# A change to a kernel

A Trainium2 kernel in Tile for eight cores. Each change is traced through the code before it is run; then its result is given, and at the end why.

## The inputs

From the reference program:

~~~python
D_MODEL = 1024
BATCH = 1
SEQ = 512
DEPTH = 2
MEM_LEN = 256
MIX_WIDTH = D_MODEL
A_WIDTH = MIX_WIDTH // 2
HGRN_HEAD_DIM = 128
HGRN_HEADS = A_WIDTH // HGRN_HEAD_DIM
HGRN_CHUNK = 64
B_WIDTH = MIX_WIDTH - A_WIDTH
CONV_WIDTH = 31
C_WIDTH = MIX_WIDTH // 2
MOBA_HEAD_DIM = 64
MOBA_HEADS = C_WIDTH // MOBA_HEAD_DIM
MOBA_BLOCK = 256
MOBA_TOPK = 3
MOBA_QCHUNK = 64
D_WIDTH = MIX_WIDTH - C_WIDTH
SGU_CHUNK = 128
SGU_GROUPS = 4
SGU_GROUP_DIM = D_WIDTH // SGU_GROUPS
XA_HEADS = 4
XA_HEAD_DIM = D_MODEL // XA_HEADS
FFN_HIDDEN = ((-(-8 * D_MODEL // 3) + 255) // 256) * 256
EVEN_IN = 4 * A_WIDTH + 2 * B_WIDTH
ODD_IN = 3 * C_WIDTH + 2 * D_WIDTH
N_EVEN = (DEPTH + 1) // 2
N_ODD = DEPTH // 2
EPS = 1e-6
kernel_name = 'hybrid_hgrn2_conv_moba_sgu_trunk'
_first_inputs = setup_float32
_narrow_inputs = setup_float32
~~~

The reference program's inputs, by name, type and shape, before any split over the cores:

~~~text
x: bfloat16 [1, 512, 1024]
mem: bfloat16 [1, 256, 1024]
norm_mix: bfloat16 [2, 1024]
norm_xattn: bfloat16 [2, 1024]
norm_ffn: bfloat16 [2, 1024]
mem_norm: bfloat16 [1024]
final_norm: bfloat16 [1024]
w_in_ab: bfloat16 [1, 1024, 3072]
w_out_ab: bfloat16 [1, 1024, 1024]
hgrn_lower_bounds: bfloat16 [3, 512]
hgrn_out_norm: bfloat16 [1, 512]
conv_dw_w: bfloat16 [1, 31, 512]
conv_dw_b: bfloat16 [1, 512]
conv_ln_g: bfloat16 [1, 512]
conv_ln_b: bfloat16 [1, 512]
w_in_cd: bfloat16 [1, 1024, 2560]
w_out_cd: bfloat16 [1, 1024, 1024]
sgu_ln_g: bfloat16 [1, 512]
sgu_ln_b: bfloat16 [1, 512]
sgu_w: bfloat16 [1, 4, 128, 128]
sgu_b: bfloat16 [1, 4, 128]
xa_wq: bfloat16 [2, 1024, 1024]
xa_wkv: bfloat16 [2, 1024, 2048]
xa_wo: bfloat16 [2, 1024, 1024]
ffn_w_in: bfloat16 [2, 1024, 5632]
ffn_w_out: bfloat16 [2, 2816, 1024]
~~~

## The kernel

This version passes the check below. Parts that the changes do not touch are left out, as marked.

~~~python
import math
from concourse import mybir
import concourse.bass as bass
F32 = mybir.dt.float32
BF = mybir.dt.bfloat16
AF = mybir.ActivationFunctionType
ALU = mybir.AluOpType
AX = mybir.AxisListType
G8 = [list(range(8))]
# ... lines 10 to 16 stand in the diff
def kernel(tc, ins, outs):
    nc = tc.nc
    out = outs[0]
    pid = nc.sync.partition_id()
    h128 = (pid // 2) * 128
    h256 = (pid // 2) * 256
    p64 = pid * 64
# ... lines 24 to 26 left out
    ld = nc.sync.dma_start
    import contextlib
    with contextlib.ExitStack() as es:
        cp = es.enter_context(tc.sbuf_pool(name="consts", bufs=1))
        wp = es.enter_context(tc.sbuf_pool(name="weights", bufs=1))
        bp = es.enter_context(tc.sbuf_pool(name="big", bufs=1))
        tp = es.enter_context(tc.sbuf_pool(name="tmp", bufs=1))
        pm = es.enter_context(tc.psum_pool(name="pmm", bufs=6))
        pt = es.enter_context(tc.psum_pool(name="ptp", bufs=2))
        ET = mybir.EngineType
        es.enter_context(tc.manual_schedule(engines={ET.PE, ET.DVE, ET.Activation, ET.SP}))
        def T(name, dt=F32, n=512):
            if dt == F32:
                return tp.tile([128, 512], F32, tag="fr", name=name, bufs=8)
            return tp.tile([128, 512], BF, tag="br", name=name, bufs=9)
        def mm_ps():
            return pm.tile([128, 512], F32, tag="mm", name="mm")
        def tp_ps():
            return pt.tile([128, 1024], BF, tag="tp", name="tp")
# ... lines 46 to 50 left out
        def after(a, b):
            tc.add_manual_dep(a.ins, b.ins.name, mybir.DependencyInfo(mybir.DependencyClass.Sync, mybir.DependencyReason.DATA), reason="gate")
        def warm(n, w=512):
            if n > 0:
                ps = mm_ps()
                for _ in range(n):
                    nc.tensor.matmul(ps[:, 0:w], wz[:, 0:128], wz[:, 0:w], start=True, stop=True)
        xt = bp.tile([128, 4, 1024], BF, tag="big1", name="xt")
        x_src = ins["x"][0].rearrange("(t p) d -> p t d", p=128)
# ... lines 60 to 66 left out
        rows1 = cp.tile([32, 128], BF, name="rows1")
        nc.vector.memset(rows1[:], 0.0)
        rows2 = cp.tile([64, 128], BF, name="rows2")
        nc.vector.memset(rows2[:], 0.0)
        ones_b = cp.tile([128, 128], BF, name="ones_b")
        nc.gpsimd.memset(ones_b[:], 1.0)
        ident = cp.tile([128, 128], BF, name="ident")
        nc.gpsimd.affine_select(out=ident[:], in_=ones_b[:], pattern=[[-1, 128]], compare_op=ALU.is_equal, fill=0.0, base=0, channel_multiplier=1)
        ld(out=rows1[0:3, :], in_=ins["hgrn_lower_bounds"][:, bass.ds(h128, 128)])
        ld(out=rows1[3:19, 0:64], in_=ins["conv_dw_w"][0, 0:16, bass.ds(p64, 64)])
        ld(out=rows1[3:18, 64:128], in_=ins["conv_dw_w"][0, 16:31, bass.ds(p64, 64)])
        ld(out=rows1[19:20, 64:128], in_=ins["conv_dw_b"][:, bass.ds(p64, 64)])
        ld(out=rows1[20:28, :], in_=ins["mem_norm"].rearrange("(c p) -> c p", p=128))
        W0 = wp.tile([128, 8, 512], BF, tag="Win", name="W0")
        w0s = ins["w_in_ab"][0].rearrange("(c p) n -> p c n", p=128)
        ld(out=W0[:, :, 0:128], in_=w0s[:, :, bass.ds(h128 + 512, 128)])
        memt = tp.tile([128, 1024], BF, name="memt")
        ld(out=memt[:], in_=ins["mem"][0, bass.ds(mh128, 128), :])
        for k, o in ((0, 1024), (1, 2560), (2, 1536), (3, 2048)):
            ld(out=W0[:, :, 256 + 64 * k:320 + 64 * k], in_=w0s[:, :, bass.ds(p64 + o, 64)])
        ld(out=W0[:, :, 128:256], in_=w0s[:, :, bass.ds(h128, 128)])
        def load_kq(l, gate=None):
            w = {}
            w["k"] = wp.tile([128, 8, 256], BF, tag="xk", name="xk", bufs=2)
            d = ld(out=w["k"][:], in_=ins["xa_wkv"][l].rearrange("(c p) n -> p c n", p=128)[:, :, bass.ds(h256, 256)])
            if gate is not None:
                after(d, gate)
            w["q"] = wp.tile([128, 8, 256], BF, tag="xq", name="xq", bufs=2)
            ld(out=w["q"][:], in_=ins["xa_wq"][l].rearrange("(c p) n -> p c n", p=128)[:, :, bass.ds(h256, 256)])
            return w
        def load_v(l, w):
            w["v"] = wp.tile([128, 8, 256], BF, tag="xv", name="xv")
            ld(out=w["v"][:], in_=ins["xa_wkv"][l].rearrange("(c p) n -> p c n", p=128)[:, :, bass.ds(h256 + 1024, 256)])
        def load_xo(l, w):
            w["o"] = wp.tile([128, 2, 1024], BF, tag="xo", name="xo")
            ld(out=w["o"][:], in_=ins["xa_wo"][l, bass.ds(h256, 256), :].rearrange("(t p) n -> p t n", p=128))
        def load_wout(src, gate=None):
            w = wp.tile([128, 8, 1024], BF, tag="WO", name="WO")
            s = src.rearrange("(w r p) n -> w p r n", w=2, r=8)
            for k in range(2):
                a = ld(out=w[k * 64:k * 64 + 64, :, :], in_=s[k])
# ... lines 108 to 113 stand in the diff
            if gate is not None:
                after(d, gate)
            return t
        def load_ffn_out(l, gate=None):
            f = wp.tile([128, 3, 1024], BF, tag="WF", name="WF")
            d = ld(out=f[:, 0:2, :], in_=ins["ffn_w_out"][l, bass.ds(p352, 256), :].rearrange("(t p) n -> p t n", p=128))
            if gate is not None:
                after(d, gate)
            ld(out=f[0:96, 2, :], in_=ins["ffn_w_out"][l, bass.ds(p352 + 256, 96), :])
            return f
        def mid_loads():
            ld(out=rows2[0:16, :], in_=ins["norm_xattn"].rearrange("l (c p) -> (l c) p", p=128))
            ld(out=rows2[16:32, :], in_=ins["norm_ffn"].rearrange("l (c p) -> (l c) p", p=128))
            ld(out=rows2[32:40, 0:64], in_=ins["hgrn_out_norm"][0].rearrange("(c p) -> c p", p=64))
            ld(out=rows2[32:40, 64:128], in_=ins["conv_ln_g"][0].rearrange("(c p) -> c p", p=64))
            ld(out=rows2[40:48, 64:128], in_=ins["conv_ln_b"][0].rearrange("(c p) -> c p", p=64))
            ld(out=rows2[48:49, 64:128], in_=ins["sgu_ln_g"][:, bass.ds(p64, 64)])
        hold = {}
        mid_loads()
        xw = load_kq(0)
        load_v(0, xw)
        load_xo(0, xw)
        WOl = load_wout(ins["w_out_ab"][0])
        xo = cp.tile([128, 512], BF, name="xo_res")
        for hf in range(2):
            ld(out=xo[hf * 64:hf * 64 + 64, :], in_=ins["x"][0, bass.ds(p64, 64), hf * 512:hf * 512 + 512])
        mhalf = cp.tile([128, 8], F32, name="mhalf")
        nc.gpsimd.memset(mhalf[:], -0.5)
        cmask = cp.tile([128, 128], BF, name="cmask")
        nc.gpsimd.affine_select(out=cmask[:], in_=ones_b[:], pattern=[[1, 128]], compare_op=ALU.is_ge, fill=0.0, base=0, channel_multiplier=-1)
        nc.gpsimd.memset(cmask[0:64, 64:128], 0.0)
        CX = cp.tile([128, 528], BF, name="CX")
# ... lines 146 to 156 left out
        bd = cp.tile([128, 64], BF, name="bd")
        nc.gpsimd.memset(bd[0:64, :], 1.0 / 128)
        nc.gpsimd.memset(bd[64:128, :], 1.0 / 512)
        epst = cp.tile([128, 1], F32, name="epst")
# ... lines 161 to 169 left out
        identf = cp.tile([128, 128], F32, name="identf")
# ... lines 171 to 176 left out
        def rsqrt(o, ms):
            return nc.gpsimd.tensor_tensor(out=o, in0=ms, in1=mhalf[0:ms.shape[0], 0:ms.shape[1]], op=ALU.pow)
        cols = cp.tile([128, 64], F32, name="cols")
        gcol = lambda a: cols[:, a:a + 8]
        RBm = cp.tile([128, 128], F32, name="RBm")
        mT = cp.tile([128, 8, 128], BF, name="mT")
        def pre_qT(w, d, ps):
            for c in range(8):
                nc.tensor.transpose(ps[:, c * 128:c * 128 + 128], w["q"][:, c, d * 128:d * 128 + 128], ident[:])
            return ps
        def pre_q(w, d, wqT):
            ps = pre_qT(w, d, tp_ps())
            if d == 0:
                nc.scalar.copy(wqT[:, d, :], ps[:])
            else:
                nc.vector.tensor_copy(wqT[:, d, :], ps[:])
        def pre_kv_mm(w, j):
            ps = mm_ps()
            for d in range(2):
                for c in range(8):
                    nc.tensor.matmul(ps[:, d * 128:d * 128 + 128], w["kv"[j]][:, c, d * 128:d * 128 + 128], mT[:, c, :], start=(c == 0), stop=(c == 7))
            return ps
        def pre_kv_ev(ps, j, kvT):
            nc.vector.tensor_tensor(out=kvT[:, 2 * j:2 * j + 2, :], in0=ps[:, 0:256].rearrange("p (a m) -> p a m", a=2),
                                    in1=RBm[:].unsqueeze(1).to_broadcast([128, 2, 128]), op=ALU.mult)
        def pre_kv(w, j, kvT):
            pre_kv_ev(pre_kv_mm(w, j), j, kvT)
        def pre_A_mm(q, wqT, kvT):
            ps = mm_ps()
            for c4 in range(4):
                c = q * 4 + c4
                for d in range(2):
                    nc.tensor.matmul(ps[:, c4 * 128:c4 * 128 + 128], wqT[:, d, c * 128:c * 128 + 128], kvT[:, d, :], start=(d == 0), stop=(d == 1))
            return ps
        def pre_A_ev(ps, q, l, A):
            nc.vector.tensor_tensor(out=A[:, q * 4:q * 4 + 4, :], in0=ps[:].rearrange("p (c m) -> p c m", c=4),
                                    in1=cols[:, l * 8 + q * 4:4 + l * 8 + q * 4].unsqueeze(2).to_broadcast([128, 4, 128]), op=ALU.mult)
        def pre_A(l, wqT, kvT):
            A = tp.tile([128, 8, 128], BF, tag="Aloc", name="Aloc")
            for q in range(2):
                pre_A_ev(pre_A_mm(q, wqT, kvT), q, l, A)
            return A
        def send_A(A):
            Aall = bp.tile([128, 8, 8, 128], BF, tag="Aall", name="Aall")
            coll(Aall[:], A[:], stream="A", repeat="R p c m -> S p R c m")
            return Aall
        def pre_B_mm(w, kvT):
            pss = []
            for q in range(2):
                ps = mm_ps()
                for d in range(2):
                    nc.tensor.matmul(ps[:], kvT[:, 2 + d, :], w["o"][:, d, q * 512:q * 512 + 512], start=(d == 0), stop=(d == 1))
                pss.append(ps)
            return pss
        def pre_B_ev(pss):
            B = tp.tile([128, 1024], BF, tag="Bloc", name="Bloc")
            nc.scalar.copy(B[:, 0:512], pss[0][:])
            nc.scalar.copy(B[:, 512:1024], pss[1][:])
            return B
        def pre_B(w, kvT):
            return pre_B_ev(pre_B_mm(w, kvT))
        def send_B(B):
            Ball = bp.tile([128, 8, 1024], BF, tag="Ball", name="Ball")
            coll(Ball[:], B[:], stream="B", repeat="R p f -> S p R f")
            return Ball
        warm(8)
        colA = cp.tile([128, 16], F32, name="colA")
# ... lines 244 to 247 left out
        for k in range(2):
            for t in range(4):
                src = xt[:, t, k * 512:k * 512 + 512]
# ... lines 251 to 256 left out
        def proj(W, lo, M, rhs, ps=None, pos=0, cs=range(8)):
# ... lines 258 to 343 left out
        GBx = cp.tile([128, 16, 64], BF, name="GBx")
# ... lines 345 to 354 left out
        wqT = tp.tile([128, 2, 1024], BF, tag="wqT", name="wqT")
        wq_ps = [pre_qT(xw, 0, pm.tile([128, 1024], BF, tag="mm", name="wqp0"))]
# ... lines 357 to 386 left out
        nc.vector.tensor_tensor_scan(out=Ub[:], data0=D0[:], data1=psK[:, 0:448], initial=0.0, op0=ALU.mult, op1=ALU.add)
        q2 = T("q2", BF)
        nc.gpsimd.tensor_tensor(out=q2[:, 64:512].rearrange("p (n t) -> p n t", t=64), in0=qin[:, 64:512].rearrange("p (n t) -> p n t", t=64),
                                in1=ep3[:, 0:7, 63:64].to_broadcast([128, 7, 64]), op=ALU.mult)
        nc.scalar.copy(RBm[:], prm[:, 0:128])
        nc.scalar.copy(wqT[:, 0, :], wq_ps[0][:])
        conv(range(0, 6))
        psA = mm_ps()
        for b in range(4):
            sl = slice(b * 128, b * 128 + 128)
            nc.tensor.matmul(psA[:, sl], kin[:, sl], qin[:, sl], start=True, stop=True)
        attT = T("attT", BF)
        nc.vector.tensor_tensor(out=attT[:].rearrange("p (b t) -> p b t", b=4), in0=psA[:].rearrange("p (b t) -> p b t", b=4),
                                in1=cmask[:].unsqueeze(1).to_broadcast([128, 4, 128]), op=ALU.mult)
        conv(range(6, 16))
        psO = mm_ps()
        U3 = Ub[:].rearrange("p (e n) -> p e n", n=7)
        for b in range(4):
            for h in range(2):
                nc.tensor.matmul(psO[0:64, b * 128:b * 128 + 128], vz[:, 2 * b + h, :], attT[:, b * 128:b * 128 + 128], start=(b == 0 and h == 0), stop=False, skip_group_check=True)
        for n in range(1, 8):
            nc.tensor.matmul(psO[0:64, n * 64:n * 64 + 64], U3[:, :, n - 1], q2[:, n * 64:n * 64 + 64], start=False, stop=(n == 7), skip_group_check=True)
        SA = T("SA", BF)
        tcv = T("tcv")
        nc.scalar.activation(tcv[0:64, :], psC[64:128, :], AF.Identity, bias=cols1[64:128, 19:20], scale=0.5)
        nc.vector.scalar_tensor_tensor(out=SA[64:128, :], in0=psC[0:64, :], scalar=0.5, in1=tcv[0:64, :], op0=ALU.mult, op1=ALU.add)
        nc.scalar.copy(SA[0:64, :], psO[0:64, :])
# ... lines 414 to 416 left out
        o_sg = nc.vector.scalar_tensor_tensor(out=SG[0:64, :], in0=tg[0:64, :], scalar=1.0, in1=ga[0:64, :], op0=ALU.add, op1=ALU.mult)
        xw1 = load_kq(1, o_sg)
        FACT = cp.tile([128, 8, 64], BF, name="FACT")
        coll(FACT[0:64, :, :], SG[0:64, :], stream="g", rearrange="R p (S t) -> S p R t")
        def hl_mm(lhsT, rhs):
            pss = [mm_ps(), mm_ps()]
            def mm(q, lo, hi):
                for c in range(lo, hi):
                    for hf in range(2):
                        nc.tensor.matmul(pss[q][hf * 64:hf * 64 + 64, 0:256], lhsT(c), rhs(c, hf * 512 + q * 256), start=(c == 0), stop=(c == 7))
            return pss, mm
        def stats(h, q, ss):
# ... lines 429 to 435 stand in the diff
            rsqrt(ss[:, 3:4], ss[:, 2:3])
            return ss[:, 3:4]
        def new_ss():
            return tp.tile([128, 8], F32, tag="nst", name="nst", bufs=3)
        def t_piece(h, q, name, gain=None):
            ps = tp_ps()
# ... lines 442 to 444 left out
            src = ps[:, 0:256].rearrange("p (c h t) -> p h c t", c=2, h=2)
            dst = o[:].rearrange("p (h c) t -> p h c t", h=2)
            if gain is None:
                hold["ghT"] = nc.vector.tensor_copy(dst, src)
            else:
                g = gain.rearrange("p (h c) -> p h c", h=2)[:, :, 2 * q:2 * q + 2]
                hold["ghT"] = nc.vector.tensor_tensor(out=dst, in0=src, in1=g.unsqueeze(3).to_broadcast([128, 2, 2, 64]), op=ALU.mult)
            return o
# ... lines 453 to 470 stand in the diff
            mm(1, 5, 8)
            nc.vector.tensor_tensor(out=h1[:, sls[1]], in0=pss[1][:, 0:256], in1=xres[:, sls[1]], op=ALU.add)
            stats(h1, 1, ss)
            ps = mm_ps()
            for i, c in enumerate(KORD):
                q, k = kslot(c)
                if i == 4:
                    hTs.append(t_piece(h1, 1, "hTx"))
                    rs = rstd(ss, 256.0)
                if i < 4:
                    for hf in range(2):
                        nc.tensor.matmul(ps[hf * 64:hf * 64 + 64, :], hTs[q][:, k, :], Aall[:, hf * 4:hf * 4 + 4, c, :], start=(i == 0), stop=False, skip_group_check=True)
            for e in range(2):
                for i in range(4, 8):
                    c = KORD[i]
# ... lines 486 to 492 stand in the diff
            for k in range(2):
                nc.vector.reduce_max(sms[k][:, 0:1], ps[:, sls[k]], axis=AX.X)
                nc.vector.tensor_scalar(sms[k][:, 1:2], sms[k][:, 0:1], rs, -1.0, op0=ALU.mult, op1=ALU.mult)
            for k in range(2):
                nc.scalar.activation(E[:, sls[k]], ps[:, sls[k]], AF.Exp, bias=sms[k][:, 1:2], scale=rs, accum_out=sms[2 + k][:, 0:1])
            for q in range(2):
                nc.vector.tensor_tensor(out=x1[:, sls[q]], in0=pss[q][:, 0:256], in1=xres[:, sls[q]], op=ALU.add)
            PT = tp.tile([128, 8, 64], BF, tag="PT", name="PT")
            pps = []
            for k in range(2):
                nc.vector.reciprocal(sms[4 + k][:, 0:1], sms[2 + k][:, 0:1])
                nc.vector.tensor_scalar_mul(P[:, sls[k]], E[:, sls[k]], sms[4 + k][:, 0:1])
                pps.append(tp_ps())
                for c in range(2):
# ... lines 507 to 516 stand in the diff
            h = T("h2", BF)
            ss = new_ss()
            def add(o, q):
                sl = slice(q * 256, q * 256 + 256)
                if scale is None:
                    nc.vector.tensor_tensor(out=o[:, sl], in0=pss[q][:, 0:256], in1=xin[:, sl], op=ALU.add)
                else:
# ... lines 524 to 529 stand in the diff
                    stats(h, q, ss)
                    if q == 0 and split:
                        mm(1, 0, split)
                    hT = t_piece(h, q, "hTf", gain)
                    if q == 0:
                        if mid is not None:
                            mid()
                        mm(1, split, 8)
                    incs.append(cc.remote_dma_broadcast_einops(HT[q][:], hT[:], remote_sem=cc.sems[q], repeat="R p k t -> S p k R t"))
                rs = rstd(ss)
                for q in range(2):
                    cc.wait_inc(cc.sems[q], incs[q], acquire=[HT[q][:]])
            if fill is not None:
                fill()
            else:
                warm(WARM_F)
            for q in range(2):
                add(xout, q)
            def late():
                pr = mm_ps()
                nc.tensor.matmul(pr[:, 0:64], rs[0:64].to_broadcast([64, 128]), identf[0:64, 0:64], start=True, stop=True)
                nc.vector.tensor_copy(rbl[:, 64:65], rs)
# ... lines 552 to 558 stand in the diff
            pa = [None] * 3
            pg = [None] * 3
            for j in range(3):
                pa[j] = mm_ps()
                pg[j] = mm_ps()
            def half(p, W, j, i0):
                for i in range(i0, i0 + 4):
                    c = KORD[i]
                    nc.tensor.matmul(p[0:Ms[j], :], W[:, c, j * 128:j * 128 + Ms[j]], rhs(c), start=(i == 0), stop=(i == 7))
# ... lines 568 to 574 stand in the diff
                half(pa[j], WA, j, 4)
            RBf = RBt[:, :, 0:64]
            v3 = lambda a: a.rearrange("p (r t) -> p r t", r=8)
            u = [None] * 3
            gate = None
            for j in range(3):
                M = Ms[j]
                za = T("za")
                d = nc.vector.tensor_mul(v3(za[0:M, :]), v3(pa[j][0:M, :]), RBf[0:M])
                gate = gate or d
                ta = T("ta")
                nc.scalar.activation(ta[0:M, :], za[0:M, :], AF.Tanh, scale=0.5)
                u[j] = T("u")
                nc.vector.scalar_tensor_tensor(out=u[j][0:M, :], in0=ta[0:M, :], scalar=1.0, in1=za[0:M, :], op0=ALU.add, op1=ALU.mult)
            for j in range(3):
                M = Ms[j]
                half(pg[j], WG, j, 0)
                half(pg[j], WG, j, 4)
# ... lines 593 to 596 left out
            with tc.collective(replica_groups=G8, shared_outs=[rtile[:]], sems=2, stream="a2a") as cc:
                incs = []
                for q in range(2):
                    part = ptile[:, q]
                    pp = [mm_ps() for _ in range(5)]
                    def mmj(s, js):
                        for j in js:
                            for hf in range(2):
                                nc.tensor.matmul(pp[4 if s == 7 else s // 2][hf * 64:hf * 64 + 64, (s % 2 if s < 7 else 0) * 256:(s % 2 if s < 7 else 0) * 256 + 256], act[0:Ms[j], j, s * 64:s * 64 + 64],
                                                 WF[0:Ms[j], j, hf * 512 + q * 256:hf * 512 + q * 256 + 256], start=(j == 0 and (q == 1 or s % 2 == 0 or s == 7)), stop=(j == 2), skip_group_check=True)
                    def evac(s):
                        if s == 6:
                            nc.scalar.copy(part[:, 6, :], pp[3][:, 0:256])
                        elif s == 7:
                            nc.vector.tensor_copy(part[:, 7, :], pp[4][:, 0:256])
                        elif s % 2 == 1:
# ... lines 613 to 619 stand in the diff
                        for s in range(8):
                            mmj(s, (0, 1))
                    for s in range(8):
                        mmj(s, (2,) if q == 0 else (0, 1, 2))
                        evac(s)
                    incs.append(cc.remote_dma_broadcast_einops(recv[q], part, remote_sem=cc.sems[q], rearrange="R p S f -> S p R f"))
                for q in range(2):
                    cc.wait_inc(cc.sems[q], incs[q], acquire=[recv[q]])
            pss = [mm_ps(), mm_ps()]
            def mm(q, lo, hi):
                for r in range(lo, hi):
                    nc.tensor.matmul(pss[q][:, 0:256], ident[:], recv[q][:, r, :], start=(r == 0), stop=(r == 7))
            return pss, mm
        kvT = tp.tile([128, 4, 128], BF, tag="kvT", name="kvT")
        pre_kv(xw, 0, kvT)
        wqp = pre_qT(xw, 1, pm.tile([128, 1024], BF, tag="mm", name="wqp"))
        nc.vector.tensor_copy(wqT[:, 1, :], wqp[:])
        psm = mm_ps()
        for r in range(8):
# ... lines 639 to 706 stand in the diff
            w1s = ins["w_in_cd"][0].rearrange("(c p) n -> p c n", p=128)
            for k, o in enumerate((p64, p64 + 512, p64 + 1536, p64 + 2048, oth64 + 2048, p64 + 1024)):
# ... lines 709 to 728 stand in the diff
        pu = mm_ps()
        pq = mm_ps()
        pk = mm_ps()
        def zv_half(i0):
            for t in range(4):
                o = pz[t // 2][:, (t % 2) * 192:(t % 2) * 192 + 192]
                for i in range(i0, i0 + 4):
                    c = KORD[i]
                    nc.tensor.matmul(o, r1(c)[:, 2 * t:2 * t + 2, :], W1[:, c, 192:384], start=(i == 0 and t % 2 == 0), stop=(i == 7), skip_group_check=True)
# ... lines 738 to 740 left out
                o = (i % 2) * 64
                nc.tensor.matmul(pu[o:o + 64, :], W1[:, c, 128:192], r1(c), start=(i < 2), stop=(i >= 6))
        def qk_all():
            for i, c in enumerate(KORD):
                nc.tensor.matmul(pq[0:64, :], W1[:, c, 0:64], r1(c), start=(i == 0), stop=(i == 7))
                nc.tensor.matmul(pk[64:128, :], W1[:, c, 64:128], r1(c), start=(i == 0), stop=(i == 7))
# ... lines 747 to 765 stand in the diff
        zg = T("zg")[:].rearrange("p (t n) -> p t n", t=4)
        psl = {}
        def logits(i):
            N = (i + 1) * 128
            psl[i] = mm_ps()
            nc.tensor.matmul(psl[i][:, 0:N], qT[0:64, i * 128:i * 128 + 128], kT[0:64, 0:N], start=True, stop=False)
            nc.tensor.matmul(psl[i][:, N - 128:N], ident[:], negm[:], start=False, stop=True)
        uc = T("uc")
        nc.scalar.copy(uc[64:128, :], pu[0:64, :])
        us = T("us")
        nc.vector.tensor_tensor(out=us[64:128, :], in0=pu[64:128, :], in1=uc[64:128, :], op=ALU.add)
        uz = T("uz")
        nc.vector.tensor_tensor(out=v3(uz[64:128, :]), in0=v3(us[64:128, :]), in1=RB1f[64:128], op=ALU.mult)
        ug = T("ug")
        nc.scalar.activation(ug[64:128, :], uz[64:128, :], AF.Gelu)
# ... lines 781 to 786 stand in the diff
        zr = tp.tile([128, 8], F32, name="zr")
# ... lines 788 to 804 stand in the diff
            logits(i)
        def rowmax(i):
            nc.vector.reduce_max(sm4[:, i:i + 1], psl[i][:, 0:(i + 1) * 128], axis=AX.X)
            nc.vector.tensor_scalar(sm4[:, 4 + i:5 + i], sm4[:, i:i + 1], RC[:, 4 + i:5 + i], -1.0, op0=ALU.mult, op1=ALU.mult)
        Es = {}
        def expo(i):
            N = (i + 1) * 128
            Es[i] = T(f"Ea{i}")[:, 0:N]
            nc.scalar.activation(Es[i], psl[i][:, 0:N], AF.Exp, bias=sm4[:, 4 + i:5 + i], scale=RC[:, 4 + i:5 + i], accum_out=sm4[:, 8 + i:9 + i])
        psOo = mm_ps()
        Ps = {}
        def norm(i):
            N = (i + 1) * 128
            nc.vector.reciprocal(sm4[:, 12 + i:13 + i], sm4[:, 8 + i:9 + i])
            Ps[i] = T(f"Pa{i}", BF)[:, 0:N]
            nc.vector.tensor_scalar_mul(Ps[i], Es[i], sm4[:, 12 + i:13 + i])
        def tr(i):
            N = (i + 1) * 128
            ps = tp_ps()
# ... lines 824 to 837 stand in the diff
            expo(i)
            if i == 1:
                norm(3)
        PTs = {3: tr(3)}
# ... lines 842 to 863 stand in the diff
        for q in range(2):
            sl = slice(q * 256, q * 256 + 256)
            mm(q, 0, 8)
            nc.vector.scalar_tensor_tensor(out=x4[:, sl], in0=pss[q][:, 0:256], scalar=rs, in1=x2[:, sl], op0=ALU.mult, op1=ALU.add)
            stats(x4, q, ss)
        rs = rstd(ss)
        y = tp.tile([128, 512], BF, name="y")
        nc.vector.scalar_tensor_tensor(out=y[:], in0=x4[:], scalar=rs, in1=gF[:], op0=ALU.mult, op1=ALU.mult)
# ... lines 872 to 875 left out
~~~

## The check

Each version is built for the chip and then run in the instruction-level simulator with its race detector on. The run must end, and the outputs must be finite and agree with the reference within bounds. A version can fail by a data race, a semaphore race, a deadlock, NaN or inf, wrong values, a read of memory that it has not written, or a refusal by the build. The simulator fills memory that was never written with NaN and refuses most reads of bytes that still belong to an earlier tile. Tile gives a tile its slot at its first write; tiles of one tag take their slots in the order in which the code first writes them, while other ready work may be reordered; a deadlock over slots is found when the kernel is built.

## Change 1, to the kernel above

~~~diff
--- before.py
+++ after.py
@@ -10,7 +10,9 @@
 EPS = 1e-6
 WARM_S = 9
 WARM_L = 2
-WARM_M = 4
+WARM_M0 = 2
+WARM_M1 = 3
+WARM_F0 = 3
 WARM_F = 6
 def input_shard_spec():
     return {}
@@ -108,6 +110,16 @@
                 if k == 0 and gate is not None:
                     after(a, gate)
             return w
+        def load_wout_cut(src):
+            w = wp.tile([128, 8, 1024], BF, tag="WO", name="WO")
+            s = src.rearrange("(w r p) n -> w p r n", w=2, r=8)
+            def piece(k, g, gate=None):
+                a = ld(out=w[k * 64:k * 64 + 64, g * 4:g * 4 + 4, :], in_=s[k][:, g * 4:g * 4 + 4, :])
+                if gate is not None:
+                    after(a, gate)
+            for k, g in ((0, 0), (0, 1), (1, 0)):
+                piece(k, g)
+            return w, lambda gate: piece(1, 1, gate)
         def load_ffn_half(l, name, off, gate=None):
             t = wp.tile([128, 8, 352], BF, tag=name, name=name)
             d = ld(out=t[:], in_=ins["ffn_w_in"][l].rearrange("(c p) n -> p c n", p=128)[:, :, bass.ds(p352 + off, 352)])
@@ -429,7 +441,7 @@
             junk = tp.tile([128, 512], BF, tag="junk", name="junk2")
             nc.scalar.activation(junk[:, 0:256], h[:, q * 256:q * 256 + 256], AF.Square, scale=1.0 / 32, accum_out=ss[:, q:q + 1])
         def rstd(ss, k=1.0):
-            ps = mm_ps()
+            ps = pt.tile([128, 512], F32, tag="tp", name="tpf")
             for q in range(2):
                 nc.tensor.matmul(ps[:, 0:1], pair[:], ss[:, q:q + 1], start=(q == 0), stop=(q == 1))
             nc.vector.tensor_scalar(ss[:, 2:3], ps[:, 0:1], EPS, k, op0=ALU.add, op1=ALU.mult)
@@ -453,18 +465,14 @@
         def kslot(c):
             return (c % 4) // 2, (c // 4) * 2 + c % 2
         KORD = [0, 1, 4, 5, 2, 3, 6, 7]
-        def xattn(l, mixT, xres, WOl, Aall, Ball, gain, load=False, fill=None):
+        def xattn(l, mixT, xres, WOl, Aall, Ball, gain, gap=None, fill=None):
             ss = new_ss()
             h1 = T("h1", BF)
             x1 = tp.tile([128, 512], F32, tag="x1", name="x1")
             pss, mm = hl_mm(lambda c: mixT[:, c, :], lambda c, o: WOl[:, c, o:o + 256])
             sls = [slice(0, 256), slice(256, 512)]
             mm(0, 0, 8)
-            g_h1 = nc.vector.tensor_tensor(out=h1[:, sls[0]], in0=pss[0][:, 0:256], in1=xres[:, sls[0]], op=ALU.add)
-            if load:
-                hold["WA1"] = load_ffn_half(1, "WA", 0, g_h1)
-                hold["WG1"] = load_ffn_half(1, "WG", 2816)
-                hold["WF1"] = load_ffn_out(1)
+            nc.vector.tensor_tensor(out=h1[:, sls[0]], in0=pss[0][:, 0:256], in1=xres[:, sls[0]], op=ALU.add)
             stats(h1, 0, ss)
             mm(1, 0, 5)
             hTs = [t_piece(h1, 0, "hTx")]
@@ -486,7 +494,10 @@
                     q, k = kslot(c)
                     for hf in range(2):
                         nc.tensor.matmul(ps[hf * 64:hf * 64 + 64, e * 256:e * 256 + 256], hTs[q][:, k, :], Aall[:, hf * 4 + 2 * e:hf * 4 + 2 * e + 2, c, :], start=False, stop=(i == 7), skip_group_check=True)
-            warm(WARM_S)
+            if gap is None:
+                warm(WARM_S)
+            else:
+                gap_ev = gap()
             sms = [tp.tile([128, 16], F32, tag="sm", name="sm", bufs=6) for _ in range(6)]
             E = T("E")
             P = T("P", BF)
@@ -507,10 +518,12 @@
                     nc.tensor.transpose(pps[k][:, c * 128:c * 128 + 128], P[:, k * 256 + c * 128:k * 256 + c * 128 + 128], ident[:])
             for k in range(2):
                 nc.vector.tensor_copy(PT[:].rearrange("p (h a c) t -> p a h c t", h=2, a=2)[:, k], pps[k][:, 0:256].rearrange("p (c h t) -> p h c t", c=2, h=2))
+            if gap is not None:
+                gap_ev()
             pss, mm = hl_mm(lambda c: PT[:, KORD[c], :], lambda c, o: Ball[:, KORD[c], o:o + 256])
             x2 = tp.tile([128, 512], F32, tag="x2", name="x2")
-            return finish(pss, mm, 5, x1, x2, gain, None, None, fill)
-        def finish(pss, mm, split, xin, xout, gain, scale, mid=None, fill=None):
+            return finish(pss, mm, 5, x1, x2, gain, None, None, None, fill)
+        def finish(pss, mm, split, xin, xout, gain, scale, pre=None, mid=None, fill=None):
             HT = [bp.tile([128, 4, 8, 64], BF, tag=f"HT{q}", name=f"HT{q}") for q in range(2)]
             RBt = bp.tile([128, 8, 65], F32, tag="RBt", name="RBt")
             rbl = tp.tile([128, 65], F32, tag="rbl", name="rbl")
@@ -524,6 +537,8 @@
                     nc.vector.scalar_tensor_tensor(out=o[:, sl], in0=pss[q][:, 0:256], scalar=scale, in1=xin[:, sl], op0=ALU.mult, op1=ALU.add)
             with tc.collective(replica_groups=G8, shared_outs=[HT[0][:], HT[1][:]], sems=2, stream="ag") as cc:
                 mm(0, 0, 8)
+                if pre is not None:
+                    pre()
                 incs = []
                 for q in range(2):
                     add(h, q)
@@ -552,7 +567,7 @@
                 hold["grb"] = nc.vector.tensor_copy(rbl[:, 0:64], pr[:, 0:64])
                 coll(RBt[:], rbl[:], stream="rb", repeat="R p t -> S p R t")
             return HT, RBt, late, rs, xout
-        def ffn(HT, RBt, late, WA, wg, wf, gate2=None):
+        def ffn(HT, RBt, late, WA, wg, wf, tail=None):
             rhs = lambda c: HT[kslot(c)[0]][:, kslot(c)[1], :, :]
             Ms = (128, 128, 96)
             act = tp.tile([128, 3, 512], BF, tag="act", name="act")
@@ -568,7 +583,7 @@
             WG = wg()
             for j in range(3):
                 half(pa[j], WA, j, 0)
-                if j == 1:
+                if j == 0:
                     late()
                     WF = wf(hold["grb"])
             for j in range(3):
@@ -613,7 +628,9 @@
                             k = s // 2
                             dst = part[:, 2 * k:2 * k + 2, :].rearrange("p s f -> p (s f)")
                             if k % 2 == 0:
-                                nc.scalar.copy(dst, pp[k][:])
+                                d = nc.scalar.copy(dst, pp[k][:])
+                                if q == 0 and s == 5 and tail is not None:
+                                    tail(d)
                             else:
                                 nc.vector.tensor_copy(dst, pp[k][:])
                     if q == 0:
@@ -639,68 +656,84 @@
             nc.tensor.matmul(psm[64:128, 0:64], bd[64:128, :], M0[64:128, r, :], start=(r == 0), stop=(r == 7))
         sqh = tp.tile([128, 8, 64], BF, name="sqh")
         nc.scalar.activation(sqh[0:64], M0[0:64], AF.Square)
+        F1 = tp.tile([64, 8, 64], BF, name="F1")
+        nc.gpsimd.tensor_tensor(out=F1[:], in0=FACT[0:64], in1=GBx[0:64, 0:8, :], op=ALU.mult)
         bc = lambda a: a.unsqueeze(1).to_broadcast([64, 8, 64])
         t1 = tp.tile([128, 8, 64], BF, name="t1")
         nc.vector.tensor_tensor(out=t1[64:128], in0=M0[64:128], in1=bc(psm[64:128, 0:64]), op=ALU.subtract)
         nc.vector.tensor_tensor(out=sqh[64:128], in0=t1[64:128], in1=t1[64:128], op=ALU.mult)
         Al = tp.tile([128, 8, 128], BF, tag="Aloc", name="Aloc")
         a0 = pre_A_mm(0, wqT, kvT)
+        hrs = tp.tile([128, 8], F32, name="hrs")
         psh = mm_ps()
-        sq4 = sqh[:].rearrange("p (h e) t -> p h e t", e=2)
-        for e in range(2):
-            nc.tensor.matmul(psh[0:64, 0:256], bd[0:64, :], sq4[0:64, :, e, :], start=(e == 0), stop=(e == 1))
-        a1 = pre_A_mm(1, wqT, kvT)
+        for h in range(4):
+            p0 = (h // 2) * 64
+            for e in range(2):
+                nc.tensor.matmul(psh[p0:p0 + 64, h % 2:h % 2 + 1], sqh[0:64, 2 * h + e, :], bd[0:64, 0:1], start=(e == 0), stop=(e == 1))
+        nc.vector.tensor_scalar_add(hrs[:, 0:2], psh[:, 0:2], EPS)
+        rsqrt(hrs[:, 4:6], hrs[:, 0:2])
         psv = mm_ps()
         for r in range(8):
-            nc.tensor.matmul(psv[64:128, 0:64], bd[64:128, :], sqh[64:128, r, :], start=(r == 0), stop=(r == 7))
-        lnv = tp.tile([128, 256], F32, name="lnv")
-        rsv = tp.tile([128, 256], BF, name="rsv")
-        for p, ps, n in ((slice(0, 64), psh, 256), (slice(64, 128), psv, 64)):
-            nc.scalar.activation(lnv[p, 0:n], ps[p, 0:n], AF.Ln, bias=epst[p, 0:1])
-            nc.scalar.activation(rsv[p, 0:n], lnv[p, 0:n], AF.Exp, scale=-0.5)
-        nc.scalar.preload_act_table_set("exp_and_others")
+            nc.tensor.matmul(psv[64:128, 0:1], sqh[64:128, r, :], bd[64:128, 0:1], start=(r == 0), stop=(r == 7))
+        nc.vector.tensor_scalar_add(hrs[64:128, 2:3], psv[64:128, 0:1], EPS)
+        nc.gpsimd.tensor_tensor(out=hrs[64:128, 6:7], in0=hrs[64:128, 2:3], in1=mhalf[64:128, 0:1], op=ALU.pow)
         nc.vector.tensor_tensor(out=t1[64:128], in0=t1[64:128], in1=GBx[64:128, 0:8, :], op=ALU.mult)
-        pre_A_ev(a0, 0, 0, Al)
+        a1 = pre_A_mm(1, wqT, kvT)
+        for c in range(4):
+            nc.scalar.activation(Al[:, c, :], a0[:, c * 128:c * 128 + 128], AF.Copy, scale=cols[:, c:c + 1])
         pre_A_ev(a1, 1, 0, Al)
         Aall = send_A(Al)
+        rsv = tp.tile([128, 256], BF, name="rsv")
+        psr = mm_ps()
+        for h in range(4):
+            p0 = (h // 2) * 64
+            nc.tensor.matmul(psr[0:64, h * 64:h * 64 + 64], hrs[p0:p0 + 64, 4 + h % 2:5 + h % 2].to_broadcast([64, 64]), identf[p0:p0 + 64, p0:p0 + 64], start=True, stop=True)
+        nc.scalar.copy(rsv[0:64, :], psr[0:64, 0:256])
+        psw = mm_ps()
+        nc.tensor.matmul(psw[64:128, 0:64], hrs[64:128, 6:7].to_broadcast([64, 64]), identf[64:128, 64:128], start=True, stop=True)
+        nc.vector.tensor_copy(rsv[64:128, 0:64], psw[64:128, 0:64])
         kps = pre_kv_mm(xw, 1)
         u2 = T("u2", BF)[:].rearrange("p (r t) -> p r t", r=8)
         nc.vector.tensor_tensor(out=u2[64:128], in0=t1[64:128], in1=bc(rsv[64:128, 0:64]), op=ALU.mult)
         nc.vector.tensor_tensor(out=u2[64:128], in0=u2[64:128], in1=GBx[64:128, 8:16, :], op=ALU.add)
-        pre_kv_ev(kps, 1, kvT)
         mixT = tp.tile([128, 8, 64], BF, tag="mixT", name="mixT")
         th = T("th")[:].rearrange("p (r t) -> p r t", r=8)
         nc.scalar.activation(th[64:128], u2[64:128], AF.Tanh)
-        Bl = pre_B(xw, kvT)
-        Ball = send_B(Bl)
-        warm(WARM_M)
-        F1 = tp.tile([64, 8, 64], BF, name="F1")
-        nc.vector.tensor_tensor(out=F1[:], in0=FACT[0:64], in1=GBx[0:64, 0:8, :], op=ALU.mult)
         nc.vector.tensor_tensor(out=t1[0:64], in0=M0[0:64], in1=F1[:], op=ALU.mult)
         for e in range(2):
             v4 = lambda a: a.rearrange("p (h e) t -> p h e t", e=2)[:, :, e, :]
             nc.vector.tensor_tensor(out=v4(mixT[0:64]), in0=v4(t1[0:64]), in1=rsv[0:64, :].rearrange("p (h t) -> p h t", h=4), op=ALU.mult)
         o_mix = nc.vector.scalar_tensor_tensor(out=mixT[64:128], in0=th[64:128], scalar=1.0, in1=u2[64:128], op0=ALU.add, op1=ALU.mult)
+        pre_kv_ev(kps, 1, kvT)
+        pB = pre_B_mm(xw, kvT)
+        Bl = pre_B_ev(pB)
+        Ball = send_B(Bl)
+        warm(WARM_M0)
         WA = load_ffn_half(0, "WA", 0, o_mix)
-        load_v(1, xw1)
         kvT1 = tp.tile([128, 4, 128], BF, tag="kvT", name="kvT1")
         wqT1 = tp.tile([128, 2, 1024], BF, tag="wqT", name="wqT1")
-        def fill0():
-            pre_kv(xw1, 0, kvT1)
-            pre_q(xw1, 0, wqT1)
-            pre_q(xw1, 1, wqT1)
-        HT, RBt, late, rs, x2 = xattn(0, mixT, xo, WOl, Aall, Ball, gcol(16), fill=fill0)
+        def gap0():
+            kp = pre_kv_mm(xw1, 0)
+            qp = [pre_qT(xw1, d, pm.tile([128, 1024], BF, tag="mm", name="wqp1")) for d in range(2)]
+            def ev():
+                for d in range(2):
+                    nc.scalar.copy(wqT1[:, d, :], qp[d][:])
+                pre_kv_ev(kp, 0, kvT1)
+            return ev
+        HT, RBt, late, rs, x2 = xattn(0, mixT, xo, WOl, Aall, Ball, gcol(16), gap=gap0, fill=lambda: warm(WARM_F0))
         nc.scalar.preload_act_table_set("gelu_and_others")
         wsT = cp.tile([128, 128], BF, name="wsT")
-        bias = cp.tile([128, 128], F32, name="sgbias")
+        gBr = cp.tile([128, 64], BF, name="gBr")
         sgw = tp.tile([128, 128], BF, name="sgw")
         bB = cp.tile([128, 64], BF, name="bB")
         sb_row = cp.tile([1, 128], BF, name="sb_row")
         gF = cp.tile([128, 512], BF, name="gF")
         def loads1(gate):
             WF = load_ffn_out(0, gate)
+            load_v(1, xw1)
             load_xo(1, xw1)
             load_w1()
+            hold["WO1"], hold["WO1_tail"] = load_wout_cut(ins["w_out_cd"][0])
             return WF
         def load_w1():
             W1 = wp.tile([128, 8, 384], BF, tag="Win", name="W1")
@@ -709,20 +742,26 @@
                 ld(out=W1[:, :, k * 64:k * 64 + 64], in_=w1s[:, :, bass.ds(o, 64)])
             hold["W1"] = W1
             ld(out=sgw[:], in_=ins["sgu_w"][0, bass.ds(pid // 2, 1), :, :].rearrange("a t s -> (a t) s"))
+            ld(out=gBr[:], in_=ins["sgu_ln_g"][0, bass.ds(p64, 64)].partition_broadcast(128))
             ld(out=bB[:], in_=ins["sgu_ln_b"][0, bass.ds(p64, 64)].partition_broadcast(128))
             ld(out=sb_row[:], in_=ins["sgu_b"][0, bass.ds(pid // 2, 1), :])
             for hf in range(2):
                 ld(out=gF[hf * 64:hf * 64 + 64, :], in_=ins["final_norm"][hf * 512:hf * 512 + 512].partition_broadcast(64))
+        pA = []
+        def pre():
+            pA.extend(pre_A_mm(q, wqT1, kvT1) for q in range(2))
+        A1l = tp.tile([128, 8, 128], BF, tag="Aloc", name="Aloc")
         def mid():
+            pre_A_ev(pA[0], 0, 1, A1l)
             pre_kv(xw1, 1, kvT1)
             wps = tp_ps()
             nc.tensor.transpose(wps[:, 0:128], sgw[:], ident[:])
             nc.vector.tensor_tensor(out=wsT[:], in0=wps[:, 0:128], in1=triu[:], op=ALU.mult)
-        pss, mm = ffn(HT, RBt, late, WA, lambda: load_ffn_half(0, "WG", 2816, hold["ghT"]), loads1)
+            pre_A_ev(pA[1], 1, 1, A1l)
+        pss, mm = ffn(HT, RBt, late, WA, lambda: load_ffn_half(0, "WG", 2816, hold["ghT"]), loads1, tail=lambda d: hold["WO1_tail"](d))
         x3 = tp.tile([128, 512], F32, tag="x3", name="x3")
-        HT1, RB1, late, _, x3 = finish(pss, mm, 0, x2, x3, colA[:, 8:16], rs, mid, lambda: None)
+        HT1, RB1, late, _, x3 = finish(pss, mm, 0, x2, x3, colA[:, 8:16], rs, pre, mid, lambda: None)
         W1 = hold["W1"]
-        A1l = pre_A(1, wqT1, kvT1)
         r1 = lambda c: HT1[kslot(c)[0]][:, kslot(c)[1], :, :]
         RB1f = RB1[:, :, 0:64]
         pz = [mm_ps(), mm_ps()]
@@ -747,19 +786,17 @@
         u_half(0)
         late()
         A1 = send_A(A1l)
+        B1 = send_B(pre_B(xw1, kvT1))
         zv_half(0)
         u_half(4)
         zv_half(4)
         qk_all()
         RC = tp.tile([128, 8], F32, name="RC")
         for k in range(2):
-            g_rc = nc.vector.tensor_copy(RC[k * 64:k * 64 + 64, 0:4], RB1[k * 64:k * 64 + 64, k:8:2, 64])
+            nc.vector.tensor_copy(RC[k * 64:k * 64 + 64, 0:4], RB1[k * 64:k * 64 + 64, k:8:2, 64])
         nc.vector.tensor_scalar_mul(RC[:, 4:8], RC[:, 0:4], 0.125)
-        WOl = load_wout(ins["w_out_cd"][0], g_rc)
+        WOl = hold["WO1"]
         v3 = lambda a: a.rearrange("p (r t) -> p r t", r=8)
-        psb = mm_ps()
-        nc.tensor.matmul(psb[64:128, 0:128], bB[:], wsT[:], start=True, stop=False)
-        nc.tensor.matmul(psb[64:128, 0:128], ones_b[0:1, 0:64], sb_row[:], start=False, stop=True)
         qT = T("qT", BF)
         kT = T("kT", BF)
         vt = tp.tile([128, 4, 64], BF, name="vt")
@@ -781,6 +818,7 @@
         for t in range(4):
             src = pz[t // 2][:, (t % 2) * 192:(t % 2) * 192 + 192]
             nc.scalar.activation(zg[:, t, :], src[:, 0:128], AF.Gelu, scale=RC[:, t:t + 1])
+        nc.scalar.copy(qT[0:64, :], pq[0:64, :])
         nc.scalar.preload_act_table_set("exp_and_others")
         bst = tp.tile([128, 4, 6], F32, name="bst")
         mv = tp.tile([128, 4, 2], F32, name="mv")
@@ -788,17 +826,17 @@
         zh = tp.tile([128, 4, 64], BF, name="zh")
         for t in range(4):
             nc.vector.bn_stats(bst[:, t, :], zg[:, t, :])
+        nc.vector.tensor_tensor(out=v3(kT[0:64, :]), in0=v3(pk[64:128, :]), in1=RB1f[64:128], op=ALU.mult)
         for t in range(4):
             nc.vector.bn_aggr(mv[:, t, :], bst[:, t, :])
         nc.vector.tensor_scalar_add(zr[:, 0:4].unsqueeze(2), mv[:, :, 1:2], EPS)
         rsqrt(zr[:, 4:8], zr[:, 0:4])
         for t in range(4):
             nc.gpsimd.tensor_scalar(zh[:, t, :], zg[:, t, 0:64], mv[:, t, 0:1], zr[:, 4 + t:5 + t], op0=ALU.subtract, op1=ALU.mult)
+        nc.gpsimd.tensor_tensor(out=zh[:], in0=zh[:], in1=gBr[:].unsqueeze(1).to_broadcast([128, 4, 64]), op=ALU.mult)
         for k in range(2):
             src = pz[k][:, 0:384].rearrange("p (t n) -> p t n", t=2)[:, :, 128:192]
             nc.vector.tensor_tensor(out=vt[:, 2 * k:2 * k + 2, :], in0=src, in1=RC[:, 2 * k:2 * k + 2].unsqueeze(2).to_broadcast([128, 2, 64]), op=ALU.mult)
-        nc.scalar.copy(qT[0:64, :], pq[0:64, :])
-        nc.vector.tensor_tensor(out=v3(kT[0:64, :]), in0=v3(pk[64:128, :]), in1=RB1f[64:128], op=ALU.mult)
         sm4 = tp.tile([128, 16], F32, name="sm4")
         IO = (3, 2, 1, 0)
         for i in IO:
@@ -824,14 +862,18 @@
             for kb in range(i + 1):
                 nc.tensor.transpose(ps[:, kb * 128:kb * 128 + 128], Ps[i][:, kb * 128:kb * 128 + 128], ident[:])
             PTk = T(f"PTa{i}", BF)[:, 0:N]
-            nc.scalar.copy(PTk, ps[:, 0:N])
+            if i % 2:
+                nc.scalar.copy(PTk, ps[:, 0:N])
+            else:
+                nc.vector.tensor_copy(PTk, ps[:, 0:N])
             return PTk
         def pv(i, PTk):
             for kb in range(i + 1):
                 nc.tensor.matmul(psOo[0:64, i * 128:i * 128 + 128], vt[:, kb, :], PTk[:, kb * 128:kb * 128 + 128], start=(kb == 0), stop=(kb == i), skip_group_check=True)
         psM = mm_ps()
-        for t in range(4):
-            nc.tensor.matmul(psM[64:128, t * 128:t * 128 + 128], zh[:, t, :], wsT[:], start=True, stop=True)
+        pM4 = psM[64:128, :].rearrange("p (t s) -> p t s", t=4)
+        nc.tensor.matmul(pM4, bB[:], wsT[:].unsqueeze(1).to_broadcast([128, 4, 128]), start=True, stop=False, skip_group_check=True)
+        nc.tensor.matmul(pM4, ones_b[0:1, 0:64], sb_row[:].unsqueeze(1).to_broadcast([1, 4, 128]), start=False, stop=False, skip_group_check=True)
         warm(WARM_L)
         for i in IO:
             rowmax(i)
@@ -842,22 +884,23 @@
         for i in IO[1:]:
             norm(i)
             PTs[i] = tr(i)
+            if i == 2:
+                for t in range(4):
+                    nc.tensor.matmul(psM[64:128, t * 128:t * 128 + 128], zh[:, t, :], wsT[:], start=False, stop=(t == 3), skip_group_check=True)
             pv(i + 1, PTs[i + 1])
-        nc.vector.tensor_copy(bias[64:128, :], psb[64:128, 0:128])
         pv(0, PTs[0])
         SA1 = tp.tile([128, 512], BF, name="SA1")
-        nc.scalar.copy(SA1[0:64, :], psOo[0:64, :])
-        mx = T("mx")
-        nc.vector.scalar_tensor_tensor(out=mx[64:128, :].rearrange("p (t s) -> p t s", t=4), in0=psM[64:128, :].rearrange("p (t s) -> p t s", t=4),
-                                       scalar=cols[64:128, 48:49], in1=bias[64:128, :].unsqueeze(1).to_broadcast([64, 4, 128]), op0=ALU.mult, op1=ALU.add)
-        nc.vector.tensor_mul(SA1[64:128, :], mx[64:128, :], ug[64:128, :])
+        nc.vector.tensor_tensor(out=SA1[64:128, :], in0=psM[64:128, :], in1=ug[64:128, :], op=ALU.mult)
+        o_sa = nc.scalar.copy(SA1[0:64, :], psOo[0:64, :])
+        hold["WA1"] = load_ffn_half(1, "WA", 0, o_sa)
+        hold["WG1"] = load_ffn_half(1, "WG", 2816)
+        hold["WF1"] = load_ffn_out(1)
         M1 = tp.tile([128, 8, 64], BF, name="M1")
         coll(M1[:], SA1[:], stream="mix", rearrange="R p (S t) -> S p R t")
-        B1 = send_B(pre_B(xw1, kvT1))
-        warm(WARM_M)
+        warm(WARM_M1)
         def loads2(gate):
             return hold["WF1"]
-        HT, RBt, late, rs, x2 = xattn(1, M1, x3, WOl, A1, B1, gcol(24), load=True)
+        HT, RBt, late, rs, x2 = xattn(1, M1, x3, WOl, A1, B1, gcol(24))
         pss, mm = ffn(HT, RBt, late, hold["WA1"], lambda: hold["WG1"], loads2)
         x4 = tp.tile([128, 512], F32, tag="x1", name="x4")
         ss = new_ss()
~~~

### Trace

1. Hunks in order.
- Constants: `WARM_M` becomes `WARM_M0`, `WARM_M1`, `WARM_F0`.
- `load_wout_cut`: WO tile in four DMAs, the last gated.
- `rstd`: PSUM tile moves from tag "mm" to tag "tp", F32 [128,512].
- `xattn`: `load` removed, `gap` added. `finish` gains `pre`, `ffn` gains `tail`, `late()` moves to j == 0.
- Mixer 0: Ln/Exp rsqrt replaced by column sums `psh`/`psv`, `hrs`, a gpsimd pow, then `psr`/`psw` broadcasts. F1 goes to gpsimd and half of Al to ScalarE.
- `gap0`: `pre_kv_mm` and two q transposes, evicted by `ev`.
- `loads1`: v, o and WO for layer 1. `gBr` is new, and `pre`/`mid` compute A1l.
- Layer 1: early `send_B`, SGU bias accumulated in `psM`, gain folded into `zh`, FFN loads gated on `o_sa`.

2. Do new names exist before use? `hold["WO1_tail"]` is set in `loads1`, called at j == 0 of the first `ffn`. `tail(d)` fires at q == 0, s == 5, where k = 2 and the ScalarE branch supplies `d`. `xw1["v"]` and `xw1["o"]` are also set in `loads1`; `mid` and `pre_B` read them afterwards. WO pieces (0,0), (0,1), (1,0), (1,1) cover both partition halves and both r halves. The old WO's last reads are in xattn 0. The positional arguments of both `finish` calls match the new signature.

3. Does the "tp" tag overflow? [128,512] F32 and [128,1024] BF are both 2048 bytes, so one bank each and 6 + 2 = 8 banks. In xattn, `hTx`, `hTx` and `tpf` are each read by VectorE before a third is needed. `mid` adds one transient. No cycle.

4. "mm" slots in xattn 0 with `gap0`: pss[0], pss[1], ps, kp, qp0, qp1 make exactly 6. ps is freed by the Exps, pss by the x1 adds, and kp and qp by `gap_ev()`. All of these are queued before `hl_mm` needs two more. `rstd` no longer takes a seventh. The count holds.

5. Slots elsewhere. In `ffn`, first writes run pa0, pr, pa1, pa2, pg0, pg1, then pg2 into a freed slot: pr is released by the copies to rbl. In `finish` of layer 0: pss[0], pA0, pA1, the kv tile, pss[1] is 5. In layer 1: pu, pr, B0, B1, pz0, pz1 is 6; pq and pk follow the releases by VectorE and ScalarE copies. Later four psl, psM and warm make 6, and psOo takes warm's slot. No deadlock.

6. Tags kvT, wqT and Aloc. `kvT1`/`wqT1` are first written in `ev`; the old tiles' last reads are `pre_B_mm` and `pre_A_mm`, already queued. `pre` reads kvT1[:,0:2], written by `pre_kv_ev(kp, 0, kvT1)`; `pre_B` reads [:,2:4], written in `mid`. A1l waits only on the earlier A send.

7. SGU algebra. The first `pM4` matmul starts the bank and covers 4×128 = 512 columns on partitions 64–127. The K = 1 bias and the four `zh` matmuls then use start=False on set bits. `zh` is multiplied by `gBr` per channel first, so psM equals gain times the old product plus the old bias. `SA1[64:128]` multiplies by ug: same function, with one PSUM input.

8. `psh`: h = 0 writes rows 0–63 column 0, h = 1 column 1, h = 2 rows 64–127 column 0, h = 3 column 1. Each group closes before the next start, and start clears bits, not data. K is always partitions 0–63, so there is one row tile. `hrs[:, 0:2]` reads only written bytes; `pow` gives columns 4:6, and column 6 is written on 64–127. Is GpSimd given PSUM? No: `hrs` is SBUF, and VectorE evacuates.

9. `psr`: does it put different row tiles into one bank? The lines are `p0 = (h // 2) * 64` and `nc.tensor.matmul(psr[0:64, h * 64:h * 64 + 64], hrs[p0:p0 + 64, ...].to_broadcast([64, 64]), identf[p0:p0 + 64, p0:p0 + 64], ...)`.
- h = 0 and 1: operands on partitions 0–63, row tile 0, columns 0–127.
- h = 2 and 3: operands on partitions 64–127, row tile 64, columns 128–255.
All four write partitions 0–63 of one bank, quadrants 0 and 1, in the same 64-row mode. Arithmetically out[m,n] = hrs[p0+n], which is correct.

10. Does anything order h = 1 before h = 2? Both are back to back on TensorE, with no semaphore between them. Their column ranges are disjoint, so no data dependence exists either. The Trainium skill's TensorE page says matmuls on different row groups run concurrently, starts about 4 ns apart. Its PSUM page says different row tiles may not access one bank at the same time: two such writes into one bank × quadrant raise a collision at four or more fp32 columns, and software must synchronize. Here there are 64 fp32 columns. Completion in program order does not help, since the streams overlap. Tile gives two TensorE instructions only queue order. This suspicion stays open as a fault.

11. Do neighbours share it? `psw` has its own tile, with row tile 64 and column tile 64. `psm` and `psv` use one row tile each. `logits` mixes K = 64 with K = 128, and psM mixes K = 128 with K = 1: different modes, not two row tiles of one mode. So `psr` is the only printed place with this pattern; lines left out cannot be compared.

12. Remaining: `AF.Copy` with a [128,1] scale reads cols 0–3, matching q = 0. F1's inputs are SBUF tiles. qT and kT are still written before `logits`. The WA, WG and WF loads gated on `o_sa` follow the last layer-0 reads. Removing Ln and the preload only affects table placement.

13. Weighing: slots, names, values and space close. The one unclosed access is `psr`, where row tiles 0 and 64 write the same bank and quadrants with nothing between them; it would surface as a PSUM bank conflict in mixer 0. Whether the race detector models row-tile overlap is the main uncertainty. If it does not, the version is expected to pass with correct values. The forecast is a data race of the PSUM bank kind.

Verdict before the run: it fails with a data race (chance of passing: 45 in 100).

### Result

The version failed with a data race.

~~~text
concourse.bass_interp.WorkerRaceCondition: Worker process crashed during simulation: 1 (exit code 1), 2 (exit code 1), 3 (exit code 1), 4 (exit code 1), 5 (exit code 1), 6 (exit code 1), 7 (exit code 1), 8 (exit code 1)
Worker 1 raised bass_rust.PsumBankConflict: PSUM bank conflict (core 0): PE WRITE(mm_606) and the earlier PE WRITE(mm_606) both use PSUM bank 1, partitions 0-31, and nothing orders them: the earlier instruction is PE instruction #411 and engine PE is only synchronized with PE instructions through #377. PSUM collision: two Tensor Engine matmuls from different row tiles (stationary operands at SBUF partitions 0 and 64, tiling mode 64x64) write the same PSUM bank quadrant (partitions 0-63 and 0-63) without ordering. The PE array runs different row tiles of one tiling mode concurrently; on trn2 th [cut]
Prior Instruction I-608 :  PE Matmult out=[dt.float32@mm_606_set+64:[[512, 64], [1, 64]]] in=[dt.float32@identf_196_set:[[128, 64], [1, 64]], dt.float32@hrs_561_set+5:[[8, 64], [0, 64]]] start_tensor_calc=True stop_tensor_calc=True tile_size=(64, 64) tile_position=(0, 0)  layer=timed_kernel
Current Instruction I-609 :  PE Matmult out=[dt.float32@mm_606_set+128:[[512, 64], [1, 64]]] in=[dt.float32@identf_196_set+8256:[[128, 64], [1, 64]], dt.float32@hrs_561_set+516:[[8, 64], [0, 64]]] start_tensor_calc=True stop_tensor_calc=True tile_size=(64, 64) tile_position=(64, 0)  layer=timed_kernel
Prior Instruction Traceback:
File "kernel.py", line 690, in kernel
nc.tensor.matmul(psr[0:64, h * 64:h * 64 + 64], hrs[p0:p0 + 64, 4 + h % 2:5 + h % 2].to_broadcast([64, 64]), identf[p0:p0 + 64, p0:p0 + 64], start=True, stop=True)
~~~

## Trying a fix

Steps 9 and 10 found this. The message's mm_606 is psr: I-608, offset +64, is h = 1 at row tile 0; I-609, offset +128, is h = 2 at row tile 64. All four heads' factors must therefore sit on partitions 0-63.

~~~diff
--- before.py
+++ after.py
@@ -668,9 +668,8 @@
         psh = mm_ps()
         for h in range(4):
-            p0 = (h // 2) * 64
             for e in range(2):
-                nc.tensor.matmul(psh[p0:p0 + 64, h % 2:h % 2 + 1], sqh[0:64, 2 * h + e, :], bd[0:64, 0:1], start=(e == 0), stop=(e == 1))
-        nc.vector.tensor_scalar_add(hrs[:, 0:2], psh[:, 0:2], EPS)
-        rsqrt(hrs[:, 4:6], hrs[:, 0:2])
+                nc.tensor.matmul(psh[0:64, h:h + 1], sqh[0:64, 2 * h + e, :], bd[0:64, 0:1], start=(e == 0), stop=(e == 1))
+        nc.vector.tensor_scalar_add(hrs[0:64, 0:4], psh[0:64, 0:4], EPS)
+        rsqrt(hrs[0:64, 4:8], hrs[0:64, 0:4])
         psv = mm_ps()
         for r in range(8):
@@ -687,6 +686,5 @@
         psr = mm_ps()
         for h in range(4):
-            p0 = (h // 2) * 64
-            nc.tensor.matmul(psr[0:64, h * 64:h * 64 + 64], hrs[p0:p0 + 64, 4 + h % 2:5 + h % 2].to_broadcast([64, 64]), identf[p0:p0 + 64, p0:p0 + 64], start=True, stop=True)
+            nc.tensor.matmul(psr[0:64, h * 64:h * 64 + 64], hrs[0:64, 4 + h:5 + h].to_broadcast([64, 64]), identf[0:64, 0:64], start=True, stop=True)
         nc.scalar.copy(rsv[0:64, :], psr[0:64, 0:256])
         psw = mm_ps()
~~~

All four psr matmuls now use row tile 0, and each head keeps its own column of psh and hrs. Columns 2 and 6 on partitions 64-127 still belong to the variance, apart from the heads' partitions 0-63. No tile is added, so slots and space are unchanged, and each output value is the same product. The remaining risk is a later fault, in the early layer-1 sends or the gated loads, that the crash hid. Chance of passing: 80 in 100.

The patched version passed the check.

The run confirms that the race is gone, that no later fault was hidden behind it, and that the values agree; the patched version was not run on a chip. The patch cures the fault and adds no wait. It gives up spreading the heads over two partition halves and two row tiles. One word of the cause is too strong: "must therefore sit on partitions 0-63". Separate PSUM banks for the two row tiles would also remove the conflict.

## Why change 1 failed

The deciding rule stands in the message and on the Trainium skill's PSUM page: TensorE writes from different row tiles of one tiling mode into one bank and quadrant need an order from software, disjoint columns or not.

Before the change the heads' sums came from `bd[0:64, :]` alone, one row tile, and the variance had its own tile `psv`.

The fault is one of the chip too: that page measured error 1004 for such writes at four or more fp32 columns, and these have 64. This kernel on a chip: not run.

The trace in hindsight. The forecast was right. Steps 9 and 10 decided it: they took the row tiles from `p0` and named h = 1 before h = 2 as the unordered pair.

Step 5 has a count that leans on a rule it does not state: "Later four psl, psM and warm make 6, and psOo takes warm's slot." In the code `psOo = mm_ps()` stands before `psM = mm_ps()` and `warm(WARM_L)`. Tile assigns slots at first write, and psM and warm are written before the first `pv`, so the count is right; which freed slot psOo takes is not printed.

Step 13's doubt, "Whether the race detector models row-tile overlap", is settled: it does. The patched version leaves the slot counts of steps 4 and 5 alone and keeps `psw` in its own tile, as in step 11. The layout in step 8 changes: the four heads now use columns 0-3 of `psh` on partitions 0-63, and `pow` fills columns 4-7 of `hrs` there.

To carry over. When matmuls with K of 64 or less are packed into one PSUM bank, work out each one's row tile from the start partition of its operands, and check that no two unordered writes from different row tiles of one tiling mode share a bank and quadrant, even in disjoint columns.
